# A change to a kernel

A Trainium2 kernel in raw Bass. Each change is traced through the code before it is run; then its result is given, and at the end why.

## The inputs

From the reference program:

~~~python
D_MODEL = 1024
BATCH = 1
SEQ = 512
DEPTH = 1
DEC_BATCH = 8
DEC_SEQ = 1
PAST_LEN = 4096
PAGE_SIZE = 128
D_A = D_MODEL
D_B = D_MODEL
N_MEM = 256
N_XHEADS = 4
D_XHEAD = D_MODEL // N_XHEADS
D_X = N_XHEADS * D_XHEAD
N_BRANCH = 3
K_A = 3
K_B = 31
D_FF = -(-8 * D_MODEL // (3 * 256)) * 256
SPLIT_SIZES = (D_A, D_A, D_A, D_B, D_B, D_X, N_BRANCH * D_MODEL)
D_IN = sum(SPLIT_SIZES)
EPS = 1e-6
kernel_name = "gated_branch_conv_xattn_decoder_step"
_drawn_inputs = setup_inputs
def setup_inputs(seed: int = 0) -> dict:
    key = jax.random.key(seed)
    ks = jax.random.split(key, 32)
    f32 = jnp.float32
    def nrm(k, shape, scale):
        return jax.random.normal(k, shape, f32) * scale
    def gain(k, shape):
        return 1.0 + 0.05 * jax.random.normal(k, shape, f32)
    L = DEPTH
    return {
        "x_prompt": nrm(ks[0], (BATCH, SEQ, D_MODEL), 1.0),
        "x_sample": nrm(ks[1], (DEC_BATCH, DEC_SEQ, D_MODEL), 1.0),
        "mem_prompt": nrm(ks[2], (BATCH, N_MEM, D_MODEL), 1.0),
        "cache_mem_k": nrm(ks[3], (L, DEC_BATCH, N_MEM, N_XHEADS, D_XHEAD), 1.0),
        "cache_mem_v": nrm(ks[4], (L, DEC_BATCH, N_MEM, N_XHEADS, D_XHEAD), 1.0),
        "state_conv_a": nrm(ks[5], (L, DEC_BATCH, K_A - 1, D_A), 1.0),
        "state_conv_b": nrm(ks[6], (L, DEC_BATCH, K_B - 1, D_B), 1.0),
        "norm_mix": gain(ks[7], (L, D_MODEL)),
        "w_in": nrm(ks[8], (L, D_MODEL, D_IN), D_MODEL ** -0.5),
        "b_gate": nrm(ks[9], (L, N_BRANCH * D_MODEL), 0.1),
        "conv_a_w": nrm(ks[10], (L, K_A, D_A), K_A ** -0.5),
        "w_out_a": nrm(ks[11], (L, D_A, D_MODEL), D_A ** -0.5),
        "conv_b_w": nrm(ks[12], (L, K_B, D_B), K_B ** -0.5),
        "conv_b_bias": nrm(ks[13], (L, D_B), 0.1),
        "ln_b_g": gain(ks[14], (L, D_B)),
        "ln_b_b": nrm(ks[15], (L, D_B), 0.1),
        "w_out_b": nrm(ks[16], (L, D_B, D_MODEL), D_B ** -0.5),
        "norm_mem": gain(ks[17], (L, D_MODEL)),
        "w_k": nrm(ks[18], (L, D_MODEL, N_XHEADS, D_XHEAD), D_MODEL ** -0.5),
        "w_v": nrm(ks[19], (L, D_MODEL, N_XHEADS, D_XHEAD), D_MODEL ** -0.5),
        "w_out_x": nrm(ks[20], (L, D_X, D_MODEL), D_X ** -0.5),
        "w_o": nrm(ks[21], (L, D_MODEL, D_MODEL), D_MODEL ** -0.5),
        "norm_ffn": gain(ks[22], (L, D_MODEL)),
        "w_ff_gate": nrm(ks[23], (L, D_MODEL, D_FF), D_MODEL ** -0.5),
        "w_ff_up": nrm(ks[24], (L, D_MODEL, D_FF), D_MODEL ** -0.5),
        "w_ff_down": nrm(ks[25], (L, D_FF, D_MODEL), D_FF ** -0.5),
        "norm_final": gain(ks[26], (D_MODEL,)),
    }
def setup_inputs(seed=0):
    import zlib
    import numpy as np
    out = dict(_drawn_inputs(seed))
    spreads = {}
    factors = {'ln_b_g': 3.178}
    for name, (base, spread) in spreads.items():
        noise = np.random.default_rng([zlib.crc32(name.encode()), seed]).standard_normal(out[name].shape)
        drawn = base * np.exp(spread * noise) if base else spread * noise
        out[name] = __import__('jax').numpy.asarray(drawn.astype(out[name].dtype))
    for name, factor in factors.items():
        out[name] = (out[name] * factor).astype(out[name].dtype)
    return out
~~~

## The kernel

This version passes the check below. Parts that the changes do not touch are left out, as marked.

~~~python
# ... lines 1 to 3 stand in the diff
from concourse import mybir
P = 128
D = 1024
KT = D // P
TP, TS = 512, 8
TOK = TP + TS
HALF = TOK // 2
N_MEM, NH, DH = 256, 4, 256
K_A, K_B = 3, 31
D_FF = 2816
FT = D_FF // P
CW = 256
HK = KT // 2
EPS = 1e-6
BATCHES = ((0, 2), (2, 4), (4, 7))
PAD = K_B - 1
SLOT = PAD + TOK
# ... lines 21 to 28 stand in the diff
    T, n = {}, 0
    def use(name, count=1):
# ... lines 31 to 43 stand in the diff
        if h:
            use(f"pt{h - 1}")
        use(f"q{h}1")
        if h == 0:
            use("btail")
        if h:
# ... lines 50 to 76 left out
def decoder_step(nc, x_prompt, x_sample, mem_prompt, cache_mem_k, cache_mem_v, state_conv_a,
# ... lines 78 to 83 left out
    T = number_uses()
# ... lines 85 to 87 left out
    wk = chunks(w_k[0].rearrange("d h e -> d (h e)"))
# ... lines 89 to 95 left out
    xs_dram = x_sample.rearrange("s t d -> (s t) d")
    sa_dram = state_conv_a[0].rearrange("s j d -> (s j) d")
    sb_dram = state_conv_b[0].rearrange("s j d -> (s j) d")
    SB_ROWS = TS * PAD // 2
# ... lines 100 to 103 left out
    def at(name, shape, dt, off):
        size = 4 * int(np.prod(shape[1:]))
        used[name] = off + size
        return nc.alloc_sbuf_tensor_at(name, shape, dt, offset=base + off)
# ... lines 108 to 110 left out
    ACTV = KT * TOK
# ... lines 112 to 115 left out
    o_h = o_mg + 4 * ACTV
    o_sm = o_h + 4 * ACTV
    w_raw = at("w_raw", [P, 2, KT, CW], f32, o_raw)
    w_h = at("w_h", [P, 2, KT, CW], f32r, o_wh)
# ... lines 120 to 124 left out
    xn = [part(b, 0) for b in (big_h, big_l)]
    br = [part(b, 1) for b in (big_h, big_l)]
    zb = [part(b, 2) for b in (big_h, big_l)]
    mn = [part(b, 1, KT * N_MEM, N_MEM) for b in (big_h, big_l)]
    kT = [part(b, 2, KT * N_MEM, N_MEM) for b in (big_h, big_l)]
    vM = [part(b, 2, 2 * D, D, KT * N_MEM) for b in (big_h, big_l)]
# ... lines 131 to 133 left out
    x_st = at("x_st", [P, 4, D], f32, o_p2h)
    nrm_2 = at("nrm_2", [P, KT, P], f32, o_p2h)
    xs_st = at("xs_st", [TS, D], f32, o_p2l)
    hsum = at("hsum", [P, TOK], f32, o_p2l + 4 * D)
    tail = 4 * FT * TOK
    rms = at("rms", [P, TOK], f32, o_bh + tail)
    sgf = at("sgf", [P, 2, TOK], f32, o_bl + tail)
    ubyb = at("ubyb", [P, KT + 1, SLOT], f32, o_ub)
    merged = at("merged", [P, KT, TOK], f32, o_mg)
    yA = at("yA", [P, KT, TOK], f32, o_h)
    sgB = at("sgB", [P, KT, TOK], f32, o_h)
# ... lines 145 to 152 stand in the diff
    k_st = at("k_st", [P, 2 * TS, DH], f32, o_mg)
    v_st = at("v_st", [P, 2, TS, DH], f32, o_mg)
    uao = at("uao", [TS + 2, D], f32, o_p2h)
    hg = [at(f"hg_{n}", [P, KT, TOK], f32r, o_ub + 4 * ACTV * i) for i, n in enumerate("hl")]
    y_st = at("y_st", [P, 4, D], f32, o_ub)
    ys_st = at("ys_st", [TS, D], f32, o_ub + 16 * D)
    gfin = at("gfin", [P, D], f32, o_ub + 20 * D)
    junk = at("junk", [P, D], f32, o_ub + 24 * D)
    o = o_sm
    sg = at("sg", [P, 2, SG], f32, o)
    p_f = at("p_f", [P, 4, N_MEM], f32, o)
    nrm_t = at("nrm_t", [P, KT, P], f32, o)
    ubo = at("ubo", [PAD + TS, D], f32, o)
    o = align(o + 8 * SG)
    qs_hl = [at(f"qs_{n}", [TS, DH], f32r, o + 4 * DH * i) for i, n in enumerate("hl")]
# ... lines 168 to 170 left out
    prm = at("prm", [P, KT, R_ALL], f32, o)
# ... lines 172 to 191 left out
    ss, rs_, mx, nb, rsum, rrec = (st[:, a:b] for a, b in ((0, 8), (8, 16), (16, 20), (20, 24), (24, 28), (28, 32)))
# ... lines 193 to 195 left out
    junk_norm = at("junk_norm", [P, D], f32, o_bh + 4 * (ACTV + KT * N_MEM))
    def flat(t):
        return t[:, :, :].rearrange("p a b -> p (a b)")
    prm_f, ubyb_f, merged_f, yA_f = flat(prm), flat(ubyb), flat(merged), flat(yA)
    def param(tile, row):
        if isinstance(tile, int):
            return prm[:, tile, row:row + 1]
        return prm_f[:, bass.ds(tile * R_ALL + row, 1)]
    ctx = ExitStack()
    with ctx:
        acc = [ctx.enter_context(nc.psum_tensor(f"acc{n}", [P, 2, 512], f32)) for n in range(4)]
        def sem(name):
            return ctx.enter_context(nc.semaphore(name))
        acc_done = sem("acc_done")
        acc_read = sem("acc_read")
        w_loaded = [sem("w_loaded0"), sem("w_loaded1")]
        w_hi = sem("w_hi")
# ... lines 213 to 219 stand in the diff
        stats_clear = sem("stats_clear")
        table_loaded = sem("table_loaded")
        refined = sem("refined")
        sumsq = sem("sumsq")
        meansq = sem("meansq")
        rootsq = sem("rootsq")
        row_scaled = sem("row_scaled")
# ... lines 227 to 232 stand in the diff
        pads = sem("pads")
        b_sig = sem("b_sig")
        ubo_stored = sem("ubo_stored")
        q_hi = sem("q_hi")
        at_hi = sem("at_hi")
        at_exp = sem("at_exp")
# ... lines 239 to 287 left out
        stored = sem("stored")
# ... lines 289 to 299 left out
        def f(ap):
            return ap.bitcast(f32)
        @block.sync
        def _(sp):
            def load(c, slot, src, col, k0=0, kn=KT):
                if isinstance(c, int) and c < C_B + 2:
                    if c >= 2:
                        sp.wait_ge(kv_w_lo, 2 * c - 2)
                else:
# ... lines 309 to 334 stand in the diff
                        src, col = sources[j % 2]
                        load((i, 4, c0 + j), j % 2, src, i * (2 * CW) + (col + (j // 2) * CW))
            for j in range(8):
                load(C_B + j, j % 2, win, (COL_BV if j % 2 else COL_BG) + j // 2 * CW)
            for j in range(4):
                load(C_Q + j, j % 2, win, COL_Q + j * CW)
            pairs(C_CX, 2, ((win, COL_AC), (win, COL_AX)))
            for j in range(8):
                load(C_X + j, j % 2, *((wox, j // 2 * CW) if j % 2 else (win, COL_GATE + BR_X * D + j // 2 * CW)))
            for j in range(4):
                load(C_BA + j, j % 2, win, COL_AB + j * CW)
            for j in range(8):
                load(C_A + j, j % 2, *((woa, j // 2 * CW) if j % 2 else (win, COL_GATE + BR_A * D + j // 2 * CW)))
            for j in range(4):
                load(C_GB + j, j % 2, win, COL_GATE + BR_B * D + j * CW)
            for j in range(4):
# ... lines 351 to 356 stand in the diff
            for p in range(4):
                for g, (k0, kn) in enumerate(((0, 8), (8, 8), (16, 6))):
                    load(C_D + 3 * p + g, (3 * p + g) % 2, wfd, p * CW, k0, kn)
            sp.wait_ge(stored, 16 * 2)
            for s in range(2):
                sp.wait_ge(kv_stored[s], 16 * 4)
            sp.wait_ge(ubo_stored, 32)
            sp.wait_ge(uao_stored, 32)
            sp.wait_ge(y_out, 16 * 5)
        @block.gpsimd
        def _(pool):
            nc.gpsimd.memset(ident[:, :], 0.0).then_inc(ident_made, 1)
            nc.gpsimd.memset(ones[:, 0:4], 1.0 / D).then_inc(const_made, 1)
# ... lines 370 to 376 left out
            for c in range(C_B):
                for s in range(2):
                    ks = slice(s * HK, (s + 1) * HK)
                    pool.wait_ge(w_hi, 2 * c + s + 1)
                    nc.gpsimd.tensor_tensor(w_l[:, c % 2, ks, :], w_raw[:, c % 2, ks, :], f(w_h[:, c % 2, ks, :]),
                                            ALU.subtract).then_inc(kv_w_lo, 1)
# ... lines 383 to 388 left out
        def _(act):
            def done(use):
                act.wait_ge(acc_done, use + 1)
            def hi_part(slot, negative=True):
                for s in range(2):
                    ks = slice(s * HK, (s + 1) * HK)
                    nc.scalar.activation(w_h[:, slot, ks, :], w_raw[:, slot, ks, :], ACT.Copy).then_inc(w_hi, 1)
                if negative:
                    nc.scalar.activation(w_l[:, slot, :, :], w_raw[:, slot, :, :], ACT.Copy, scale=-1.0) \
                        .then_inc(w_neg, 1)
            def split(c, slot, last_use=None):
                act.wait_ge(w_loaded[slot], (c // 2 + 1) * 16)
                if last_use is not None:
                    done(last_use)
                hi_part(slot, c >= C_B)
            def split_in_loop(i, per_body, c0, j, last_use):
                act.wait_ge(w_loaded[j % 2], i * (8 * per_body) + 16 * ((c0 + j) // 2 + 1))
                done(last_use)
# ... lines 407 to 446 stand in the diff
                if 1 <= c <= NH:
                    use = T[f"kt{c - 1}"]
                    done(use)
                    nc.scalar.activation(kT[0][:, 2 * (c - 1):2 * c, :], acc[use % 4][:, :, 0:N_MEM],
                                         ACT.Copy).then_inc(kv_hi, 1)
# ... lines 452 to 460 stand in the diff
                    u0 = i * 8 + (T["b"] + 4 * p)
                    split_in_loop(i, 4, C_B, 2 * p + 1, u0 - 1)
                    for j in range(2):
                        done(u0 + j)
                        act.wait_ge(acc_read, u0)
# ... lines 466 to 468 left out
            def probs_t(h):
                use = T[f"pt{h}"]
                done(use)
                nc.scalar.activation(pt_hl[0][:, :, :], acc[use % 4][:, :, :], ACT.Copy).then_inc(at_hi, 1)
            def out_t(h):
                use = T[f"o{h}"]
                done(use)
                nc.scalar.activation(br[0][:, 2 * h:2 * h + 2, 0:TP], acc[use % 4][:, :, :], ACT.Copy) \
# ... lines 477 to 482 stand in the diff
                if h and j == 0:
                    done(T[f"s{h - 1}"])
                nc.scalar.activation(two(q_hl[0][:, j, :]), halves(use), ACT.Copy).then_inc(q_hi, 1)
            for h in range(NH):
                split(C_Q + h + 1, (h + 1) % 2, T["b"] + 15 if h == 0 else T[f"q{h - 1}1"])
# ... lines 488 to 491 left out
                if h == 0:
                    act.wait_ge(acc_read, T["btail"] + 1)
                    act.dma_start(conv_b_prompt[0, 0], ubo[0:PAD, :]).then_inc(ubo_stored, 16)
                    act.dma_start(conv_b_sample[0, :, PAD - 1, :], ubo[PAD:PAD + TS, :]).then_inc(ubo_stored, 16)
# ... lines 496 to 499 left out
                nc.scalar.activation(qs_hl[0][:, :], acc[use % 4][0:TS, 0, 0:DH], ACT.Copy).then_inc(at_hi, 1)
# ... lines 501 to 508 left out
                for t in range(4):
                    nc.scalar.activation(p_f[:, t, :], acc[use % 4][:, t // 2, (t % 2) * N_MEM:(t % 2 + 1) * N_MEM],
                                         ACT.Exp, bias=nb[:, t:t + 1], scale=DH ** -0.5,
                                         accum_out=rsum[:, t:t + 1]).then_inc(at_exp, 1)
# ... lines 513 to 519 left out
            def c_copy(n, use):
                done(use)
                nc.scalar.activation(two(sg[:, n, 2:SG]), halves(use), ACT.Copy).then_inc(c_copied, 1)
# ... lines 523 to 532 left out
            nc.scalar.activation(p32[:, :], acc[use % 4][0:NH * TS, 0, 0:N_MEM], ACT.Exp, bias=nb32,
                                 scale=DH ** -0.5, accum_out=rsum32).then_inc(ss_exp, 1)
            act.wait_ge(acc_read, T["qb31"] + 1)
            load_v(1)
            for q in range(8):
# ... lines 538 to 547 left out
                nc.scalar.activation(br[0][:, 2 * h:2 * h + 2, TP + 4 * n:TP + 4 * n + 4],
                                     acc[use % 4][:, 0, 0:8].rearrange("p (e s) -> p e s", e=2),
                                     ACT.Copy).then_inc(v_hi, 1)
                if q + 2 < 8:
                    load_v(q + 2)
            def gate_stage(t0, c0, row, sig):
                with act.Fori(0, 2) as i:
                    for p in range(2):
                        u0 = i * 8 + (t0 + 4 * p)
                        split_in_loop(i, 4, c0, 2 * p + 1, u0 - 1)
                        for j in range(2):
                            done(u0 + j)
                            act.wait_ge(acc_read, u0)
                            nc.scalar.activation(two(sg[:, j, 2:SG]), halves(t0 + 4 * p + j), ACT.Sigmoid,
                                                 bias=param(i * 4 + (2 * p + j), row)).then_inc(sig, 1)
# ... lines 563 to 565 left out
            for n in range(KT):
# ... lines 567 to 569 left out
                nc.scalar.activation(br[0][:, n, :], yA[:, n, :], ACT.Copy).then_inc(ba_hi, 1)
            act.wait_ge(acc_read, T["ctail"] + 1)
            act.dma_start(conv_a_prompt[0, 0], uao[0:2, :]).then_inc(uao_stored, 16)
            act.dma_start(conv_a_sample[0, :, 1, :], uao[2:2 + TS, :]).then_inc(uao_stored, 16)
            gate_stage(T["a"], C_A, R_BG + BR_A, a_sig)
            def gate_b(n, use):
# ... lines 576 to 580 left out
                nc.scalar.activation(two(sgB[:, n, :]), halves(use), ACT.Sigmoid,
                                     bias=prm[:, n, R_BG + BR_B:R_BG + BR_B + 1]).then_inc(gb_sig, 1)
# ... lines 583 to 593 left out
            def z_hi_part(k):
# ... lines 595 to 597 left out
                nc.scalar.activation(zb[0][:, k, :], ubyb[:, k, 0:TOK], ACT.Copy).then_inc(z_hi, 1)
# ... lines 599 to 610 left out
            nc.scalar.activation(two(sg[:, 1, 0:TOK]), halves(gb + 5), ACT.Sqrt, bias=eps).then_inc(ln_root, 1)
# ... lines 612 to 621 left out
            for n in range(KT):
# ... lines 623 to 625 left out
                nc.scalar.activation(br[0][:, n, :], merged[:, n, :], ACT.Copy).then_inc(m_hi, 1)
            done(T["ob"] + 7)
            for t in range(4):
                act.dma_start(x_st[:, t, :], x_prompt[0, t * P:(t + 1) * P, :]).then_inc(x_again, 16)
            act.dma_start(xs_st[:, :], xs_dram).then_inc(x_again, 16)
            for n in range(KT):
# ... lines 632 to 640 left out
                nc.scalar.activation(two(hg[0][:, n, :]), halves(use), ACT.Copy,
                                     scale=prm[:, n, R_FFN:R_FFN + 1]).then_inc(h_hi, 1)
            def middle(i, u_gate, u_up, root=False):
                split_next(i, 1, u_gate - 1)
                if root:
                    done(T["r"])
                    nc.scalar.activation(two(rms[:, :]), halves(T["r"]), ACT.Sqrt, bias=eps).then_inc(r_root, 1)
# ... lines 648 to 651 left out
                for j in range(2):
                    act.wait_ge(acc_read, u_up + (1 + j))
                    nc.scalar.activation(mid_f[0][:, bass.ds(i * (2 * TOK) + j * TOK, TOK)], sg[:, j, 0:TOK],
                                         ACT.Copy).then_inc(f_hi, 1)
# ... lines 656 to 664 left out
            for c in range(C_D + 1, C_END):
# ... lines 666 to 672 left out
                act.wait_ge(w_loaded[c % 2], (c // 2 + 1) * 16)
# ... lines 674 to 676 left out
            for part_n, (a, b, read) in enumerate(y_cols):
                act.wait_ge(acc_read, read)
                for t in range(5):
                    src = y_st[:, t, a:b] if t < 4 else ys_st[:, a:b]
                    rows = P if t < 4 else TS
                    if n:
                        act.wait_ge(y_sq, n)
                    nc.scalar.activation(junk[0:rows, 0:b - a], src, ACT.Square,
                                         accum_out=ssy[0:rows, 5 * part_n + t:5 * part_n + t + 1]).then_inc(y_sq, 1)
                    n += 1
                if part_n == 0:
                    nc.scalar.activation(t_[:, 0:1], t_[:, 1:2], ACT.Sqrt).then_inc(table_loaded, 1)
            act.wait_ge(y_step, 2)
            nc.scalar.activation(rfin[:, :], ssy[:, 0:5], ACT.Sqrt).then_inc(y_root, 1)
# ... lines 691 to 697 left out
        def _(dve):
            V = nc.vector
            def done(use):
                dve.wait_ge(acc_done, use + 1)
            dve.wait_ge(stats_clear, 1)
            steps = 0
            def step(ins):
                nonlocal steps
                ins.then_inc(refined, 1)
                steps += 1
                dve.wait_ge(refined, steps)
            def refine(v, root, t, r):
                step(V.reciprocal(r, root))
                step(V.tensor_tensor(t, r, r, ALU.mult))
# ... lines 712 to 738 stand in the diff
                done(use)
                V.tensor_tensor(buf[:, :, 0:rows], blocks(use, rows),
                                prm[:, :, gain_row:gain_row + 1].broadcast_to([P, KT, rows]),
                                ALU.mult).then_inc(acc_read, 1)
            def norm_lo(dst, cols, rows, buf):
                nonlocal lo_count
                lo_count += 1
                dve.wait_ge(nrm_hi, lo_count)
                V.tensor_tensor(dst[1][:, :, cols], buf[:, :, 0:rows], f(dst[0][:, :, cols]),
                                ALU.subtract).then_inc(nrm_lo, 1)
            bufs = (nrm_t, nrm_2)
            for n in range(2):
# ... lines 751 to 785 stand in the diff
                w = prm[:, :, row:row + taps].rearrange("p k (s j) -> p k s j", s=1) \
                    .broadcast_to([P, KT, samples, taps])
                if c > 5:
                    dve.wait_ge(state_sum, c - 5)
                else:
                    dve.wait_ge(nrm_lo, lo_count)
                V.tensor_tensor(prod, blocks(use, samples * taps).rearrange("p k (s j) -> p k s j", j=taps), w,
                                ALU.mult).then_inc(acc_read, 1)
# ... lines 794 to 799 stand in the diff
            V.memset(ubyb[:, 1:KT + 1, 0:PAD], 0.0).then_inc(pads, 1)
            def conv(tile, steps):
                y = ubyb_f[:, bass.ds(tile * SLOT, TP)]
                for k in steps:
                    if not isinstance(tile, int) or tile or k:
                        dve.wait_ge(cv_step, tile * K_B + min(k, K_B))
                    if k == K_B:
                        V.scalar_tensor_tensor(
                            ubyb_f[:, bass.ds(tile * SLOT + TP, TS)], ubyb_f[:, bass.ds(tile * SLOT + (SLOT + PAD + TP), TS)],
                            param(tile, R_CB + K_B - 1), flat(ysb)[:, bass.ds(tile * TS, TS)], ALU.mult, ALU.add) \
                            .then_inc(cs_step, 1)
                        continue
                    u = ubyb_f[:, bass.ds(tile * SLOT + (SLOT + k), TP)]
                    w = param(tile, R_CB + k)
                    if k == 0:
                        ins = V.tensor_scalar(y, u, w, param(tile, R_CBIAS), ALU.mult, ALU.add)
                    else:
                        ins = V.scalar_tensor_tensor(y, u, w, y, ALU.mult, ALU.add)
                    ins.then_inc(cv_step, 1)
# ... lines 819 to 821 left out
            for i in range(2):
                for p in range(2):
# ... lines 824 to 834 left out
                    for j in range(2):
                        n = 4 * i + 2 * p + j
                        done(u0 + 2 + j)
                        V.tensor_tensor(two(ubyb[:, n + 1, PAD:SLOT]), halves(u0 + 2 + j), two(sg[:, j, 2:SG]),
                                        ALU.mult).then_inc(acc_read, 1 if j else 3)
            conv(1, range(29, K_B))
            dve.wait_ge(acc_read, T["b"] + 16)
            hi_count = 0
            def lo_part(use, dst, src, release=1):
# ... lines 844 to 846 left out
                dve.wait_ge(at_hi, hi_count)
                ins = V.tensor_tensor(dst[1], src, f(dst[0]), ALU.subtract)
                if release:
                    ins.then_inc(acc_read, release)
            def q_lo(h, j):
# ... lines 852 to 855 left out
                V.tensor_tensor(two(q_hl[1][:, j, :]), halves(use), two(f(q_hl[0][:, j, :])),
                                ALU.subtract).then_inc(acc_read, 1)
# ... lines 858 to 863 left out
            def sample_scores(h, u):
# ... lines 865 to 867 left out
                for s in range(4):
                    for m in range(2):
                        a = (4 * u + s) * 2 + m
                        col = (4 * u + s) * NH + h
                        ins = V.scalar_tensor_tensor(
# ... lines 873 to 875 left out
            def score_max(h):
# ... lines 877 to 881 left out
                V.tensor_scalar(nb[:, :], mx[:, :], -(DH ** -0.5), None, ALU.mult).then_inc(at_max, 1)
            def normalise(h, release):
# ... lines 884 to 886 left out
                V.tensor_tensor(p_f[:, :, :], p_f[:, :, :],
                                rrec[:, :].rearrange("p (t m) -> p t m", m=1).broadcast_to([P, 4, N_MEM]),
                                ALU.mult).then_inc(acc_read, release)
            taps = (0, 14, 20, 25, 25)
            for h in range(NH):
# ... lines 892 to 898 left out
                if h == 0:
                    done(T["btail"])
                    V.tensor_copy(ubo[:, :].rearrange("p (b c) -> p b c", b=2),
                                  acc[T["btail"] % 4][0:PAD + TS, :, :]).then_inc(acc_read, 1)
# ... lines 903 to 938 left out
            with dve.Fori(0, 2) as i:
                for p in range(2):
                    u0 = i * 12 + (T["cx"] + 6 * p)
                    def piece(n, use, static, release):
                        done(use)
                        dve.wait_ge(v_hi, i * 4 + (2 * p + n + 1))
                        cols = slice(TP + 4 * n, TP + 4 * n + 4)
# ... lines 946 to 1019 left out
            for k in range(KT):
                ins = V.tensor_tensor(two(ubyb[:, k, 0:TOK]), two(ubyb[:, k, 0:TOK]), halves(gb), ALU.subtract)
# ... lines 1022 to 1068 left out
            for n in range(KT):
# ... lines 1070 to 1078 left out
                V.scalar_tensor_tensor(two(hg[1][:, n, :]), halves(use), param(n, R_FFN), two(f(hg[0][:, n, :])),
                                       ALU.mult, ALU.subtract).then_inc(acc_read, 1)
            def middle(i, u_gate, u_up, gate, up, release):
# ... lines 1082 to 1086 left out
                for j in range(2):
                    dve.wait_ge(f_sig, i * 2 + (j + 1))
                    V.tensor_tensor(sg[:, j, 0:TOK], sg[:, j, 0:TOK], sgf[:, j, :], ALU.mult).then_inc(f_step, 1)
                for j in range(2):
                    dve.wait_ge(f_step, i * 4 + (j + 1))
                    V.tensor_tensor(sg[:, j, 0:TOK], sg[:, j, 0:TOK], rms[:, :], ALU.mult).then_inc(f_step, 1)
# ... lines 1093 to 1097 left out
                for j in range(2):
                    dve.wait_ge(f_hi, i * 2 + (j + 1))
                    cols = bass.ds(i * (2 * TOK) + j * TOK, TOK)
# ... lines 1101 to 1110 left out
            def rows_out(p):
                for j in range(2):
                    use = T[f"y{p}"] + j
                    cols = slice((2 * p + j) * P, (2 * p + j + 1) * P)
                    done(use)
                    V.tensor_copy(y_st[:, :, cols], acc[use % 4][:, 0, :].rearrange("p (t c) -> p t c", c=P))
                    V.tensor_copy(ys_st[:, cols], acc[use % 4][0:TS, 1, 0:P]).then_inc(acc_read, 1)
# ... lines 1118 to 1128 left out
            V.tensor_scalar(ssy[:, 0:5], rfin[:, :], 1.0 / D, EPS, ALU.mult, ALU.add).then_inc(y_step, 1)
# ... lines 1130 to 1133 left out
            for t in range(5):
                rows = P if t < 4 else TS
# ... lines 1136 to 1139 left out
        def _(pe):
            M = nc.tensor
            def free(use):
                if not isinstance(use, int) or use >= 4:
                    pe.wait_ge(acc_read, use - 3)
            def flip(out, src):
                rows = src.shape[0]
                return M.transpose(out, src, ident[0:rows, 0:rows])
            def flip8(use, src, rows):
                for k in range(KT):
                    last = flip(acc[use % 4][:, k // 4, (k % 4) * P:(k % 4) * P + rows], src[0:rows, k * P:(k + 1) * P])
                last.then_inc(acc_done, 1)
            def flip8_back(use, src, cols, count):
                for k in range(KT):
                    last = flip(acc[use % 4][0:count, k // 4, (k % 4) * P:(k % 4 + 1) * P], src(k)[:, cols])
                last.then_inc(acc_done, 1)
            def tile_hi(slot, j, use, x, k_at=0, ks=KT, start=True, first_half=None, ready=None,
                        beside=None):
                out = acc[use % 4]
                cols = slice(j * P, (j + 1) * P)
                for k in range(ks):
                    if ready is not None:
                        pe.wait_ge(ready[0], ready[1] + k + 1)
                    if first_half is not None and k % HK == 0:
                        pe.wait_ge(w_hi, first_half(k // HK))
# ... lines 1165 to 1172 left out
            def tile_lo(slot, j, use, x, k_at=0, ks=KT, stop=True, loaded=None):
                out = acc[use % 4]
                cols = slice(j * P, (j + 1) * P)
                if loaded is not None:
                    pe.wait_ge(w_rest[slot], turn(loaded) * 16)
                for k in range(ks):
                    for b in range(2):
                        last = M.matmul(out[:, b, 0:HALF], w_l[:, slot, k, cols],
# ... lines 1181 to 1186 left out
            def chunk(c, slot, use, static, x, ready=None):
                def halves_of(s):
                    if isinstance(c, int):
                        return c * 2 + (s + 1)
                    return c[0] * (2 * c[1]) + (2 * c[2] + s + 1)
                for j in range(2):
                    free(use + j)
                    tile_hi(slot, j, static + j, x, ready=None if j else ready,
                            first_half=None if j else halves_of)
# ... lines 1196 to 1219 stand in the diff
                        if m == 0 and k % HK == 0:
                            pe.wait_ge(kv_w_lo, 2 * c + k // HK + 1)
                        last = M.matmul(acc[use % 4][:, m, 0:CW], mn[0][:, k, rows], w_l[:, c % 2, k, :],
                                        start=False, stop=k == KT - 1)
                last.then_inc(acc_done, 1)
                if 1 <= c <= NH:
                    use = T[f"kt{c - 1}"]
                    free(use)
                    pe.wait_ge(acc_read, T[f"kv{c - 1}"] + 1)
                    for e in range(2):
                        for m in range(2):
# ... lines 1231 to 1243 stand in the diff
                    for j in range(4):
                        if j == 1 and ready is not None:
                            pe.wait_ge(*ready)
                        chunk((i, 4, c0 + j), j % 2, i * 8 + (t0 + 2 * j), t0 + 2 * j, xs[j % 2])
            pairs(T["b"], C_B, (xn, xn))
            def q_tile(h, j):
                use = T[f"q{h}{j}"]
                free(use)
                tile(h % 2, j, use, xn, c=None if j else C_Q + h).then_inc(acc_done, 1)
            def probs_t(h):
                use = T[f"pt{h}"]
                free(use)
                pe.wait_ge(acc_read, T[f"s{h}"] + 1)
                for t in range(4):
                    for m in range(2):
                        last = flip(acc[use % 4][:, m, t * P:(t + 1) * P], p_f[:, t, m * P:(m + 1) * P])
                last.then_inc(acc_done, 1)
            def sample_rows(h, u):
# ... lines 1262 to 1264 left out
                for s in range(4):
                    row = ident_r[:, 4 * u + s:4 * u + s + 1].broadcast_to([TS, P])
# ... lines 1267 to 1269 left out
                last.then_inc(acc_done, 1)
            def out_t(h):
                use = T[f"o{h}"]
                free(use)
                if h == 0:
                    pe.wait_ge(kv_lo, 4)
                pe.wait_ge(acc_read, T[f"pt{h}"] + 1)
                for e in range(2):
                    for m in range(2):
                        cols = slice(h * DH + e * P, h * DH + (e + 1) * P)
# ... lines 1280 to 1282 left out
                last.then_inc(acc_done, 1)
            for h in range(NH):
# ... lines 1285 to 1302 left out
                last.then_inc(acc_done, 1)
# ... lines 1304 to 1311 left out
                last.then_inc(acc_done, 1)
            free(T["c0"])
            tile(0, 0, T["c0"], xn, c=C_CX).then_inc(acc_done, 1)
# ... lines 1315 to 1317 left out
            tile(0, 1, T["c1"], xn).then_inc(acc_done, 1)
# ... lines 1319 to 1325 left out
            last.then_inc(acc_done, 1)
# ... lines 1327 to 1331 left out
            last.then_inc(acc_done, 1)
            pe.wait_ge(ss_step, 4)
            for q in range(8):
# ... lines 1335 to 1348 left out
                if q == 1:
                    def beside(k):
                        for n in ((), (), (), (0, 1), (2, 3), (4, 5), (6, 7))[k]:
                            last = piece_0(n)
                            if n == KT - 1:
                                last.then_inc(acc_done, 1)
                    tile(half, 0, u0, xn, c=C_CX + q, beside=beside).then_inc(acc_done, 1)
                else:
                    tile(half, 0, u0, xn, c=C_CX + q).then_inc(acc_done, 1)
# ... lines 1358 to 1387 left out
            for c in range(4):
# ... lines 1389 to 1399 left out
                for j in range(2):
                    use = T["wo"] + 2 * c + j
                    cols = slice((2 * c + j) * P, (2 * c + j + 1) * P)
# ... lines 1403 to 1466 left out
    for i, shape in enumerate(_OUTS):
# ... lines 1468 to 1471 left out
~~~

## The check

Each version is built for the chip and then run in the instruction-level simulator with its race detector on. The run must end, and the outputs must be finite and agree with the reference within bounds. A version can fail by a data race, a semaphore race, a deadlock, NaN or inf, wrong values, a read of memory that it has not written, or a refusal by the build. The simulator fills memory that was never written with NaN and refuses most reads of bytes that still belong to an earlier tile. The race detector takes semaphore waits and drains, with what follows from them, as order. Queue order serves between TensorE's matmuls and transposes, except in the row-tile case below; on another engine it does not order a compute instruction's write after an earlier compute instruction's read, whatever the distance. It also counts as data races, when nothing orders them, two engines on one PSUM bank and 32-partition quadrant, reads included; two matmuls from different row tiles of one tiling mode into one bank and quadrant; and two Pool instructions in which different Q7 cores both read or both write the same 16 partitions, the cores being counted from each operand's start partition. A wait on an engine's compute instruction covers its earlier compute instructions. Most reads of SBUF or PSUM bytes last written under another tensor's name are refused, padding included.

## Change 1, to the kernel above

~~~diff
--- before.py
+++ after.py
@@ -1,3 +1,4 @@
+import itertools
 from contextlib import ExitStack
 import numpy as np
 import concourse.bass as bass
@@ -21,8 +22,9 @@
 SG = 2 + TOK
 COL_AB, COL_AC, COL_AX, COL_BV, COL_BG, COL_Q, COL_GATE = (n * D for n in range(7))
 BR_A, BR_B, BR_X = range(3)
-(R_MEM, R_MIX, R_BG, R_CA, R_CB, R_CBIAS, R_LNG, R_LNB, R_FFN, R_ALL) = (
-    0, 1, 2, 5, 8, 39, 40, 41, 42, 43)
+(R_MIX, R_BG, R_CA, R_CB, R_CBIAS, R_LNG, R_LNB, R_FFN, R_MEM, R_ALL) = (
+    0, 1, 4, 7, 38, 39, 40, 41, 42, 43)
+R_ROWS = R_MEM
 C_KV, C_B, C_Q, C_CX, C_X, C_BA, C_A, C_GB, C_OB, C_WO, C_F, C_D, C_END = (
     0, 8, 16, 20, 28, 36, 40, 48, 52, 56, 60, 82, 94)
 def number_uses():
@@ -31,13 +33,17 @@
         nonlocal n
         T[name] = n
         n += count
-    use("param")
+    use("gm")
     use("mem", 2)
     for c in range(8):
         use(f"kv{c}")
         if 1 <= c <= NH:
             use(f"kt{c - 1}")
-        use(f"prep{c}")
+        if c == 0:
+            use("param")
+        else:
+            use(f"prep{c - 1}")
+    use("prep7")
     use("b", 16)
     for h in range(NH):
         use(f"q{h}0")
@@ -145,8 +151,9 @@
     h_sb = at("h_sb", [P, KT, TOK], f32, o_h)
     stage = [at(f"stage{n}", [P, D], f32, o_ub + 4 * D * n if n < 8 else o_h + 4 * D * (n - 6))
              for n in range(10)]
-    prow = at("prow", [R_ALL, D], f32, o_h)
+    prow = at("prow", [R_ROWS, D], f32, o_h)
     kv_f = at("kv_f", [P, 2, 2, CW], f32, o_h + 4 * D)
+    gm_row = at("gm_row", [KT, P], f32, o_h + 8 * D)
     q_hl = [at(f"q_{n}", [P, 2, TOK], f32r, o_h + 8 * TOK * i) for i, n in enumerate("hl")]
     pt_hl = [at(f"pt_{n}", [P, 2, TP], f32r, o_h + 16 * TOK + 8 * TP * i) for i, n in enumerate("hl")]
     p32 = at("p32", [NH * TS, N_MEM], f32, o_h)
@@ -213,7 +220,9 @@
         w_neg = sem("w_neg")
         kv_w_lo = sem("kv_w_lo")
         w_rest = [sem("w_rest0"), sem("w_rest1")]
+        w_first = sem("w_first")
         row_in = [sem(f"row_in{n}") for n in range(10)]
+        gm_in = sem("gm_in")
         prow_in = sem("prow_in")
         const_made = sem("const_made")
         ident_made = sem("ident_made")
@@ -227,6 +236,7 @@
         nrm_hi = sem("nrm_hi")
         nrm_lo = sem("nrm_lo")
         kv_hi = sem("kv_hi")
+        mv_hi = sem("mv_hi")
         kv_lo = sem("kv_lo")
         kv_stored = [sem("kv_stored0"), sem("kv_stored1")]
         state_sum = sem("state_sum")
@@ -309,26 +319,28 @@
                     sp.wait_ge(w_rest[slot], turn(c) * 16 - 16)
                 sp.dma_start(w_raw[:, slot, 0:kn, :], src[:, k0:k0 + kn, bass.ds(col, CW)]) \
                     .then_inc(w_loaded[slot], 16)
-            for n in range(2):
-                sp.dma_start(stage[n][:, :], mem_prompt[0, n * P:(n + 1) * P, :]).then_inc(row_in[n], 16)
-            sp.dma_start(prow[R_CB:R_CB + K_B, :], conv_b_w[0]).then_inc(prow_in, 16)
-            sp.dma_start(prow[R_CA:R_CA + K_A, :], conv_a_w[0]).then_inc(prow_in, 16)
-            sp.dma_start(prow[R_BG:R_BG + 3, :], b_gate[0].rearrange("(b d) -> b d", d=D)).then_inc(prow_in, 16)
-            sp.dma_start(prow[R_LNG:R_LNG + 1, :], ln_b_g).then_inc(prow_in, 16)
-            sp.dma_start(prow[R_LNB:R_LNB + 1, :], ln_b_b).then_inc(prow_in, 16)
-            load(0, 0, wk, 0)
+            def rows(n, src):
+                count = src.shape[0]
+                sp.dma_start(stage[n][0:count, :], src).then_inc(row_in[n], 16)
+            def x_rows(n):
+                rows(2 + n, x_prompt[0, n * P:(n + 1) * P, :])
+            rows(0, mem_prompt[0, 0:P, :])
+            sp.dma_start(w_raw[:, 0, 0:HK, :], wk[:, 0:HK, 0:CW]).then_inc(w_first, 16)
+            rows(1, mem_prompt[0, P:2 * P, :])
+            sp.dma_start(w_raw[:, 0, HK:KT, :], wk[:, HK:KT, 0:CW]).then_inc(w_loaded[0], 16)
             load(1, 1, wk, CW)
-            for n in range(4):
-                sp.dma_start(stage[2 + n][:, :], x_prompt[0, n * P:(n + 1) * P, :]).then_inc(row_in[2 + n], 16)
-            sp.dma_start(stage[6][0:TS, :], xs_dram).then_inc(row_in[6], 16)
-            for n in range(2):
-                sp.dma_start(stage[7 + n][0:SB_ROWS, :], sb_dram[n * SB_ROWS:(n + 1) * SB_ROWS, :]) \
-                    .then_inc(row_in[7 + n], 16)
-            sp.dma_start(stage[9][0:2 * TS, :], sa_dram).then_inc(row_in[9], 16)
+            x_rows(0)
+            x_rows(1)
             for c in range(2, 8):
                 load(c, c % 2, wk if c < 4 else wv, (c % 4) * CW)
-            sp.dma_start(conv_b_sample[0, :, 0:PAD - 1, :], state_conv_b[0, :, 1:PAD, :]).then_inc(stored, 16)
-            sp.dma_start(conv_a_sample[0, :, 0:1, :], state_conv_a[0, :, 1:2, :]).then_inc(stored, 16)
+                if c < 4:
+                    x_rows(c)
+                if c == 3:
+                    rows(6, xs_dram)
+                elif 4 <= c < 6:
+                    rows(c + 3, sb_dram[(c - 4) * SB_ROWS:(c - 3) * SB_ROWS, :])
+                elif c == 6:
+                    rows(9, sa_dram)
             def pairs(c0, bodies, sources):
                 with sp.Fori(0, bodies) as i:
                     for j in range(4):
@@ -351,6 +363,8 @@
                 load(C_OB + j, j % 2, wob, j * CW)
             for j in range(4):
                 load(C_WO + j, j % 2, wo, j * CW)
+            sp.dma_start(conv_b_sample[0, :, 0:PAD - 1, :], state_conv_b[0, :, 1:PAD, :]).then_inc(stored, 16)
+            sp.dma_start(conv_a_sample[0, :, 0:1, :], state_conv_a[0, :, 1:2, :]).then_inc(stored, 16)
             with sp.Fori(0, FT // 2) as i:
                 load((i, 2, C_F), 0, wfg, i * CW)
                 load((i, 2, C_F + 1), 1, wfu, i * CW)
@@ -407,40 +421,47 @@
                 hi_part(j % 2)
             act.wait_ge(stats_clear, 1)
             nc.scalar.activation(rfin[:, 0:1], rfin[:, 0:1], ACT.Sqrt).then_inc(table_loaded, 1)
-            for w, row in ((norm_mem, R_MEM), (norm_mix, R_MIX), (norm_ffn, R_FFN),
-                           (conv_b_bias, R_CBIAS)):
-                act.dma_start(prow[row:row + 1, :], w).then_inc(prow_in, 16)
+            act.dma_start(gm_row[:, :], norm_mem.rearrange("a (k p) -> (a k) p", p=P)).then_inc(gm_in, 16)
+            for w, row, count in ((norm_mix, R_MIX, 1), (conv_b_w[0], R_CB, K_B), (conv_a_w[0], R_CA, K_A),
+                                  (b_gate[0].rearrange("(b d) -> b d", d=D), R_BG, 3), (ln_b_g, R_LNG, 1),
+                                  (ln_b_b, R_LNB, 1), (norm_ffn, R_FFN, 1), (conv_b_bias, R_CBIAS, 1)):
+                act.dma_start(prow[row:row + count, :], w).then_inc(prow_in, 16)
             def squares(n, rows):
                 act.wait_ge(row_in[n], 16)
                 act.wait_ge(sumsq, n)
                 nc.scalar.activation(junk_norm[0:rows, :], stage[n][0:rows, :], ACT.Square,
                                      accum_out=ss[0:rows, n:n + 1]).then_inc(sumsq, 1)
-            act.wait_ge(meansq, 1)
-            nc.scalar.activation(rs_[:, 0:2], ss[:, 0:2], ACT.Sqrt).then_inc(rootsq, 1)
             def norm_tile(use, dst, cols, rows, src=nrm_t):
                 act.wait_ge(acc_read, use + 1)
                 nc.scalar.activation(dst[:, :, cols], src[:, :, 0:rows], ACT.Copy).then_inc(nrm_hi, 1)
-            split(0, 0)
+            act.wait_ge(w_first, 16)
+            nc.scalar.activation(w_h[:, 0, 0:HK, :], w_raw[:, 0, 0:HK, :], ACT.Copy).then_inc(w_hi, 1)
             norm_tile(T["mem"], mn[0], slice(0, P), P)
+            act.wait_ge(w_loaded[0], 16)
+            nc.scalar.activation(w_h[:, 0, HK:KT, :], w_raw[:, 0, HK:KT, :], ACT.Copy).then_inc(w_hi, 1)
             norm_tile(T["mem"] + 1, mn[0], slice(P, 2 * P), P, nrm_2)
+            act.wait_ge(meansq, 1)
+            nc.scalar.activation(rs_[:, 0:2], ss[:, 0:2], ACT.Sqrt).then_inc(rootsq, 1)
             split(1, 1)
-            for batch, (a, b) in enumerate(BATCHES[1:]):
+            def root(batch, a, b):
                 for n in range(a, b):
                     squares(n, TS if n == 6 else P)
-                act.wait_ge(meansq, batch + 2)
+                act.wait_ge(meansq, batch + 1)
                 nc.scalar.activation(rs_[:, a:b], ss[:, a:b], ACT.Sqrt).then_inc(rootsq, 1)
+            root(1, *BATCHES[1])
             for c in range(8):
                 use = T[f"kv{c}"]
                 if c >= 1:
                     split(c + 1, (c + 1) % 2, T[f"kv{c - 1}"])
-                    if c < 6:
-                        rows = P if c < 5 else TS
-                        norm_tile(T[f"prep{c - 1}"], xn[0], slice((c - 1) * P, (c - 1) * P + rows), rows)
+                    if 2 <= c < 7:
+                        rows = P if c < 6 else TS
+                        norm_tile(T[f"prep{c - 2}"], xn[0], slice((c - 2) * P, (c - 2) * P + rows), rows)
+                    if c == 3:
+                        root(2, *BATCHES[2])
+                act.wait_ge(acc_read, use + 1)
                 if c >= 4:
-                    done(use)
-                    nc.scalar.activation(vM[0][:, :, (c - 4) * CW:(c - 3) * CW], acc[use % 4][:, :, 0:CW],
-                                         ACT.Copy).then_inc(kv_hi, 1)
-                act.wait_ge(acc_read, use + 1)
+                    nc.scalar.activation(vM[0][:, :, (c - 4) * CW:(c - 3) * CW], kv_f[:, c % 2, :, :],
+                                         ACT.Copy).then_inc(mv_hi, 1)
                 dst = kout if c < 4 else vout
                 act.dma_start(dst[:, :, (c % 4) * CW:(c % 4 + 1) * CW], kv_f[:, c % 2, :, :]) \
                     .then_inc(kv_stored[c % 2], 16)
@@ -452,9 +473,6 @@
             def load_k(h, u):
                 act.dma_start(k_st[:, u * TS:(u + 1) * TS, :], kcache[:, u * TS:(u + 1) * TS, h * DH:(h + 1) * DH]) \
                     .then_inc(k_loaded[u], 16)
-            act.wait_ge(acc_read, T["b"])
-            for u in range(2):
-                load_k(0, u)
             act.wait_ge(state_sum, 3)
             with act.Fori(0, 2) as i:
                 for p in range(2):
@@ -477,6 +495,8 @@
                     .then_inc(at_hi, 1)
             for s in range(2):
                 act.wait_ge(kv_stored[s], 16 * 4)
+            for u in range(2):
+                load_k(0, u)
             def q_part(h, j):
                 use = T[f"q{h}{j}"]
                 done(use)
@@ -712,27 +732,20 @@
                 step(V.tensor_tensor(t, t, v, ALU.mult))
                 step(V.tensor_scalar(t, t, -0.5, 1.5, ALU.mult, ALU.add))
                 step(V.tensor_tensor(r, r, t, ALU.mult))
-            for n in range(2):
-                dve.wait_ge(row_in[n], 16)
-                if n:
-                    dve.wait_ge(sumsq, 1)
-                V.scalar_tensor_tensor(junk_norm[:, :], stage[n][:, :], 1.0, stage[n][:, :], ALU.mult, ALU.mult,
-                                       accum_out=ss[:, n:n + 1]).then_inc(sumsq, 1)
             def norm_rows(batch, a, b):
                 dve.wait_ge(sumsq, b)
                 V.tensor_scalar(ss[:, a:b], ss[:, a:b], 1.0 / D, EPS, ALU.mult, ALU.add).then_inc(meansq, 1)
                 dve.wait_ge(meansq, batch + 1)
                 dve.wait_ge(rootsq, batch + 1)
                 refine(ss[:, a:b], rs_[:, a:b], t_[:, a:b], rs_[:, a:b])
-                for n in range(a, b):
+                for n in range(max(a, 2), b):
                     rows = TS if n == 6 else P
                     V.tensor_scalar(stage[n][0:rows, :], stage[n][0:rows, :], rs_[0:rows, n:n + 1], None,
                                     ALU.mult).then_inc(row_scaled, 1)
             def blocks(use, rows):
                 return acc[use % 4][:, :, :].rearrange("p b (k r) -> p (b k) r", r=P)[:, :, 0:rows]
-            norm_rows(0, *BATCHES[0])
-            done(T["param"])
-            V.tensor_copy(prm[:, :, :], blocks(T["param"], R_ALL)).then_inc(acc_read, 1)
+            done(T["gm"])
+            V.tensor_copy(prm[:, :, R_MEM], acc[T["gm"] % 4][:, 0, 0:KT]).then_inc(acc_read, 1)
             dve.wait_ge(acc_read, 1)
             lo_count = 0
             def norm_gain(use, gain_row, rows, buf):
@@ -751,35 +764,21 @@
                 norm_gain(T["mem"] + n, R_MEM, P, bufs[n])
             for n in range(2):
                 norm_lo(mn, slice(n * P, (n + 1) * P), P, bufs[n])
-            for batch in (1, 2):
-                norm_rows(batch, *BATCHES[batch])
-            hi_count = 0
-            for c in range(8):
-                use = T[f"kv{c}"]
-                done(use)
-                if c >= 4:
-                    hi_count += 1
-                    dve.wait_ge(kv_hi, hi_count)
-                    cols = slice((c - 4) * CW, (c - 3) * CW)
-                    V.tensor_tensor(vM[1][:, :, cols], acc[use % 4][:, :, 0:CW], f(vM[0][:, :, cols]),
-                                    ALU.subtract).then_inc(kv_lo, 1)
-                if c >= 2:
-                    dve.wait_ge(kv_stored[c % 2], 16 * (c // 2))
-                V.tensor_copy(kv_f[:, c % 2, :, :], acc[use % 4][:, :, 0:CW]).then_inc(acc_read, 1)
-                if 1 <= c <= NH:
-                    use = T[f"kt{c - 1}"]
-                    done(use)
-                    hi_count += 1
-                    dve.wait_ge(kv_hi, hi_count)
-                    V.tensor_tensor(kT[1][:, 2 * c - 2:2 * c, :], acc[use % 4][:, :, 0:N_MEM],
-                                    f(kT[0][:, 2 * c - 2:2 * c, :]), ALU.subtract).then_inc(acc_read, 1)
+            for n in range(2):
+                if n:
+                    dve.wait_ge(sumsq, 1)
+                V.scalar_tensor_tensor(junk_norm[:, :], stage[n][:, :], 1.0, stage[n][:, :], ALU.mult, ALU.mult,
+                                       accum_out=ss[:, n:n + 1]).then_inc(sumsq, 1)
+            norm_rows(0, *BATCHES[0])
+            def prep(c):
+                nonlocal lo_count
                 use = T[f"prep{c}"]
                 if c < 5:
                     rows = P if c < 4 else TS
                     dve.wait_ge(nrm_lo, lo_count)
                     norm_gain(use, R_MIX, rows, nrm_t)
                     norm_lo(xn, slice(c * P, c * P + rows), rows, nrm_t)
-                    continue
+                    return
                 done(use)
                 taps, row, samples = (PAD, R_CB, TS // 2) if c < 7 else (K_A - 1, R_CA, TS)
                 prod = nrm_t[:, :, 0:samples * taps].rearrange("p k (s j) -> p k s j", j=taps)
@@ -794,6 +793,36 @@
                 dve.wait_ge(acc_read, use + 1)
                 dst = ysb[:, :, (c - 5) * samples:(c - 4) * samples] if c < 7 else ysa[:, :, :]
                 V.tensor_reduce(dst, prod, AX.X, ALU.add).then_inc(state_sum, 1)
+            for c in range(8):
+                use = T[f"kv{c}"]
+                done(use)
+                if c >= 2:
+                    dve.wait_ge(kv_stored[c % 2], 16 * (c // 2))
+                for m in range(2):
+                    ins = V.tensor_scalar(kv_f[:, c % 2, m, :], acc[use % 4][:, m, 0:CW], rs_[:, m:m + 1], None,
+                                          ALU.mult)
+                ins.then_inc(acc_read, 1)
+                if 1 <= c <= NH:
+                    use = T[f"kt{c - 1}"]
+                    done(use)
+                    dve.wait_ge(kv_hi, c)
+                    V.tensor_tensor(kT[1][:, 2 * c - 2:2 * c, :], acc[use % 4][:, :, 0:N_MEM],
+                                    f(kT[0][:, 2 * c - 2:2 * c, :]), ALU.subtract).then_inc(acc_read, 1)
+                if c == 0:
+                    done(T["param"])
+                    V.tensor_copy(prm[:, :, 0:R_ROWS], blocks(T["param"], R_ROWS)).then_inc(acc_read, 1)
+                    dve.wait_ge(acc_read, T["param"] + 1)
+                    norm_rows(1, *BATCHES[1])
+                else:
+                    prep(c - 1)
+                if c == 2:
+                    norm_rows(2, *BATCHES[2])
+                if c >= 4:
+                    dve.wait_ge(mv_hi, c - 3)
+                    cols = slice((c - 4) * CW, (c - 3) * CW)
+                    V.tensor_tensor(vM[1][:, :, cols], kv_f[:, c % 2, :, :], f(vM[0][:, :, cols]),
+                                    ALU.subtract).then_inc(kv_lo, 1)
+            prep(7)
             dve.wait_ge(state_sum, 3)
             V.tensor_tensor(ysb[:, :, :], ysb[:, :, :],
                             prm[:, :, R_CBIAS:R_CBIAS + 1].broadcast_to([P, KT, TS]), ALU.add).then_inc(state_sum, 1)
@@ -1196,24 +1225,31 @@
                 for j in range(2):
                     tile_lo(slot, j, static + j, x, loaded=None if j else c).then_inc(acc_done, 1)
             pe.wait_ge(ident_made, 3)
-            pe.wait_ge(prow_in, 16 * 9)
-            flip8(T["param"], prow, R_ALL)
+            pe.wait_ge(gm_in, 16)
+            flip(acc[T["gm"] % 4][:, 0, 0:KT], gm_row[:, :]).then_inc(acc_done, 1)
             for n in range(2):
-                pe.wait_ge(row_scaled, n + 1)
+                pe.wait_ge(row_in[n], 16)
                 flip8(T["mem"] + n, stage[n], P)
+            def prep(c):
+                use = T[f"prep{c}"]
+                free(use)
+                if c < 5:
+                    pe.wait_ge(row_scaled, c + 1)
+                else:
+                    pe.wait_ge(row_in[c + 2], 16)
+                flip8(use, stage[c + 2], (P, P, P, P, TS, SB_ROWS, SB_ROWS, 2 * TS)[c])
             for c in range(8):
                 use = T[f"kv{c}"]
                 free(use)
                 for m in range(2):
-                    if c == 0:
-                        pe.wait_ge(nrm_lo, m + 1)
                     rows = slice(m * P, (m + 1) * P)
-                    for k in range(KT):
-                        if m == 0 and k % HK == 0:
+                    for n, k in itertools.product(range(2), range(KT)):
+                        if c == 0 and k == 0:
+                            pe.wait_ge(nrm_lo if n else nrm_hi, m + 1)
+                        if m == 0 and n == 0 and k % HK == 0:
                             pe.wait_ge(w_hi, 2 * c + k // HK + 1)
-                        for n in range(2):
-                            M.matmul(acc[use % 4][:, m, 0:CW], mn[n][:, k, rows], w_h[:, c % 2, k, :],
-                                     start=k == 0 and n == 0, stop=False)
+                        M.matmul(acc[use % 4][:, m, 0:CW], mn[n][:, k, rows], w_h[:, c % 2, k, :],
+                                 start=k == 0 and n == 0, stop=False)
                 for m in range(2):
                     rows = slice(m * P, (m + 1) * P)
                     for k in range(KT):
@@ -1231,13 +1267,13 @@
                             last = flip(acc[use % 4][:, e, m * P:(m + 1) * P],
                                         kv_f[:, (c - 1) % 2, m, e * P:(e + 1) * P])
                     last.then_inc(acc_done, 1)
-                use = T[f"prep{c}"]
-                free(use)
-                if c < 5:
-                    pe.wait_ge(row_scaled, c + 3)
+                if c == 0:
+                    free(T["param"])
+                    pe.wait_ge(prow_in, 16 * 8)
+                    flip8(T["param"], prow, R_ROWS)
                 else:
-                    pe.wait_ge(row_in[c + 2], 16)
-                flip8(use, stage[c + 2], (P, P, P, P, TS, SB_ROWS, SB_ROWS, 2 * TS)[c])
+                    prep(c - 1)
+            prep(7)
             pe.wait_ge(nrm_lo, 7)
             def pairs(t0, c0, xs, ready=None):
                 with pe.Fori(0, 2) as i:
~~~

### Trace

1. Hunks in order.
 - `itertools` is imported.
 - Parameter rows are renumbered, with `R_MEM` = 42 and `R_ROWS` = 42.
 - Uses: `gm` comes first, `param` follows kv0, and each prep lags by one chunk.
 - SBUF: `prow` has 42 rows, and `gm_row` is new at `o_h + 8 * D`.
 - Semaphores `w_first`, `gm_in` and `mv_hi` are new.
 - SP: chunk 0 comes in halves, row loads are interleaved, and `prow` loads leave. The state copies move behind the C_WO loads.
 - ACT: it issues the `prow` loads, splits chunk 0 in halves, runs `root`, and takes `vM[0]` from `kv_f`. `load_k(0, u)` is later.
 - DVE: sums of squares follow the mem norm, `kv_f` is scaled by `rs_`, and `prep` is a function.
 - PE: new order, with product loops n then k.

2. Rows. R_MIX 0, R_BG 1-3, R_CA 4-6, R_CB 7-37, R_CBIAS 38, R_LNG 39, R_LNB 40, R_FFN 41. These are 42 rows from eight DMAs (1, 31, 3, 3, 1, 1, 1, 1), matching `pe.wait_ge(prow_in, 16 * 8)`. Column 42 comes from `flip(acc[...][:, 0, 0:KT], gm_row[:, :])`: an [8,128] source gives [128,8], and entry (p,k) is norm_mem[128k+p], the layout that `norm_gain` needs. Its read is behind `dve.wait_ge(acc_read, 1)`. The later copy writes only 0:42 and is waited on with `T["param"] + 1`.

3. Use numbers: gm 0, mem 1-2, kv0 3, param 4, kv1 5, kt0 6, prep0 7, kv2 8, kt1 9, prep1 10, kv3 11, kt2 12, prep2 13, kv4 14, kt3 15, prep3 16, kv5 17, prep4 18, kv6 19, prep5 20, kv7 21, prep6 22, prep7 23, b 24. PE emits that order. DVE increments `acc_read` once each in that order: kv, kt, then param or prep(c-1), with prep(7) last. The shift of b from 23 to 24 rotates the acc tiles. Printed accesses use `% 4` of the static number, and loop bodies advance by 4, 8 or 12, so tiles stay aligned. `free(param)` needs acc_read 1, and `free(23)` needs 20. No bank is shared by a reader and the next writer.

4. Does `gm_row` overlap something? `kv_f` covers `o_h`+4096..8191, and `gm_row` covers 8192..8703. `stage[8]` is at `o_h + 4 * D * 2`, which is 8192, so they overlap. `stage[8]` is loaded by `rows(8, ...)` after `load(5, ...)`, which waited `kv_w_lo` >= 8. The eighth increment needs `w_hi` 8, from `split(3, 1, T["kv1"])`, which waits for kv1 on PE, later than the flip of `gm_row`. The write is ordered after the read. `stage[8]` is then read only in the 120 rows that its DMA wrote.

5. Chunk 0. `w_first` covers 0:HK and `w_loaded[0]` = 16 the rest. ACT raises `w_hi` 1 and 2 after each wait. Pool follows `w_hi`, so both halves are landed for it. Chunk 2's load waits `kv_w_lo` 2, so its increments cannot meet the wait for 16. Then `split(2)` wants 32 and `split(8)` wants 80 = five loads. These agree.

6. Is the missing scale right? `mn` is now mem times gain without the row factor. The kv output has memory tokens on partitions, so `rs_[:, m:m + 1]` per half is the same product. kT (through the flip of `kv_f`) and `vM` (from `kv_f`) are both scaled. `norm_rows(0)` precedes the loop, and each `step` waits for its result, so `rs_` is finished. `range(max(a, 2), b)` is empty for batch 0, so `row_scaled` counts stages 2-6, and `prep` waits c+1 = 1..5.

7. DVE reads `stage[0]` and `stage[1]` with no `row_in` wait. `norm_gain` waited for the mem flips, and PE waited for `row_in` before them. `junk_norm` writes are separated by `sumsq` 1, and ACT's `squares(2)` waits `sumsq` 2.

8. Deadlock, start. ACT: half split, norm_tile mem 0 (acc_read 2), half split, norm_tile mem 1 (acc_read 3), meansq 1, root, split 1, then root(1). DVE gives acc_read 1-3, gets `nrm_hi` 1-2, gives nrm_lo 2, sumsq 2 and meansq 1. PE kv0 needs nrm_hi/nrm_lo 2 and kv_w_lo 2, all earlier. DVE then does kv0, param and norm_rows(1); ACT's root(1) provides sumsq 4 and gets meansq 2. PE param needs `prow_in`, issued earlier by ACT. This closes.

9. Middle trip. DVE c=2: kv2, kt1 (`kv_hi` 2 from ACT c=2), then prep(1), whose `norm_lo` wants the norm_tile of ACT c=3. ACT c=3 first does split(4) (done kv2), then norm_tile(prep1), then root(2), whose meansq 3 comes from DVE's `norm_rows(2)` directly after prep(1). ACT has not yet asked for kv3. Rows 5 and 6 follow load(3), which needs kv_w_lo 4, from chunk 1, split before the loop. PE prep(2) waits row_scaled 3, which follows. No cycle.

10. Later trips. DVE c=4: kv4, kt3 with kv_hi 4, prep(3) needing ACT c=5's norm_tile, then mv_hi 1. ACT c=4 gave mv_hi after acc_read kv4, and split(6) in c=5 needs kv4 done and load 6 (kv_w_lo 10, from chunk 4). Last: DVE c=5 prep(4) uses ACT c=6, the last norm_tile, with TS rows. c=7: kv7, prep(6), mv_hi 4, then prep(7). All provided.

11. Is `kv_f` rewritten while still read? ACT's copy for c=4 is covered by DVE's `mv_hi` wait before c=6, and the DMA by `kv_stored`. DVE's own subtract at c=4 reads slot 0, and queue order does not protect that read. At c=5 prep(4)'s `norm_gain` raises acc_read, ACT waits for it, gives nrm_hi 7, and DVE waits for that in `norm_lo`; this covers the subtract. For the c=5 subtract, prep(5) in trip 6 runs `dve.wait_ge(acc_read, use + 1)` before slot 1 is rewritten at c=7. PE's kt reads end before DVE's `done(kt)`.

12. `nrm_2` shares bytes with `kT[0]`. ACT first writes kT in c=1 after acc_read kv1+1, behind DVE's mem `norm_lo`; its own read of `nrm_2` is behind nrm_hi. `nrm_t` reuse in prep waits nrm_lo or state_sum. `sg` over `nrm_t` in ACT is behind state_sum 3, given by prep 5, 6, 7.

13. Dropping `act.wait_ge(acc_read, T["b"])`: `load_k` writes over stages 5-7, but is now issued after the b loop, whose waits `acc_read, u0` with u0 >= 24 cover all preps. `q_hl` over `kv_f` still follows kv_stored 64, and DVE's last subtract is behind those acc_read counts. PE's `kv_lo` 4 implies every `mv_hi`. Any waiter on `kv_hi` in left-out lines cannot be checked.

14. PE kv accumulation: per m one bank, start only at n=0, k=0, and stop at the lo part's last k. Trip 0 waits nrm_hi m+1, then nrm_lo m+1; `w_hi` is waited in m=0, n=0 for both k halves. The moved state copies touch rows disjoint from the other stores and are still waited with `stored` 32.

15. New operands are legal: DVE takes one PSUM tensor and an SBUF [P,1] scalar with fp32 output; ACT reads SBUF. Names such as `rows`, `root` and `prep` are local, and `hi_count = 0` still precedes its later use.

16. No fault found. The riskiest accesses are `gm_row` under `stage[8]`, closed by the `kv_w_lo` wait of load(5), and the `kv_f` rewrite after DVE's own subtract, closed by the nrm_hi and acc_read waits. The forecast is a pass, with the remaining doubt in left-out lines.

Verdict before the run: it passes the check (chance of passing: 88 in 100).

### Result

The version passed the check. It also gave the right result on a Trainium2 chip.

## Why change 1 passed

A near version failed with a data race:

~~~text
PsumBankConflict: PSUM bank conflict (core 0): DVE READ(acc3) and the earlier Activation READ(acc3) both use PSUM bank 6, partitions 0-31, and nothing orders them: the earlier instruction is Activation instruction #45 and engine DVE is only synchronized with Activation instructions through #43.
Prior Instruction I-627 : ACT Activation wait:S[acc_done]>=16 out=[dt.float32r@big_h_52_set+9856:[[12480, 128], [1, 512]]] in=[dt.float32@acc3_set:[[1024, 128], [512, 2], [1, 256]], 0, 1, 0] func=ActivationFunctionType.Copy  update:S[kv_hi]++1
[cut]
~~~

From that version to this one:

~~~diff
--- before.py
+++ after.py
@@ -237,4 +237,5 @@
         nrm_lo = sem("nrm_lo")
         kv_hi = sem("kv_hi")
+        mv_hi = sem("mv_hi")
         kv_lo = sem("kv_lo")
         kv_stored = [sem("kv_stored0"), sem("kv_stored1")]
@@ -461,5 +462,5 @@
                 if c >= 4:
                     nc.scalar.activation(vM[0][:, :, (c - 4) * CW:(c - 3) * CW], kv_f[:, c % 2, :, :],
-                                         ACT.Copy).then_inc(kv_hi, 1)
+                                         ACT.Copy).then_inc(mv_hi, 1)
                 dst = kout if c < 4 else vout
                 act.dma_start(dst[:, :, (c % 4) * CW:(c % 4 + 1) * CW], kv_f[:, c % 2, :, :]) \
@@ -770,5 +771,4 @@
                                        accum_out=ss[:, n:n + 1]).then_inc(sumsq, 1)
             norm_rows(0, *BATCHES[0])
-            hi_count = 0
             def prep(c):
                 nonlocal lo_count
@@ -806,6 +806,5 @@
                     use = T[f"kt{c - 1}"]
                     done(use)
-                    hi_count += 1
-                    dve.wait_ge(kv_hi, hi_count)
+                    dve.wait_ge(kv_hi, c)
                     V.tensor_tensor(kT[1][:, 2 * c - 2:2 * c, :], acc[use % 4][:, :, 0:N_MEM],
                                     f(kT[0][:, 2 * c - 2:2 * c, :]), ALU.subtract).then_inc(acc_read, 1)
@@ -820,6 +819,5 @@
                     norm_rows(2, *BATCHES[2])
                 if c >= 4:
-                    hi_count += 1
-                    dve.wait_ge(kv_hi, hi_count)
+                    dve.wait_ge(mv_hi, c - 3)
                     cols = slice((c - 4) * CW, (c - 3) * CW)
                     V.tensor_tensor(vM[1][:, :, cols], kv_f[:, c % 2, :, :], f(vM[0][:, :, cols]),
~~~

The easiest place to break is trip c = 4, where ACT makes two high parts. It writes `vM[0]` from `kv_f` first, then `kT[0]` from `acc[use % 4]` for kt3.

DVE takes them in the other order: kt3 first, then `prep(3)`, then the `vM[1]` subtract. The passing version counts them apart. `dve.wait_ge(kv_hi, c)` with c = 4 can only be met by the fourth kT copy, and `dve.wait_ge(mv_hi, c - 3)` by the first vM copy.

In the near version both copies raised `kv_hi`. After three kT copies the vM copy made it 4, so DVE's `hi_count` of 4 at kt3 was met before ACT read the tile. The message fits: the unordered ACT read has `wait:S[acc_done]>=16`, which is use 15, kt3, and 15 % 4 = 3 gives acc3. It raises `kv_hi`, and DVE is synchronized only through #43, likely the vM copy, while the read is #45.

The deciding rule is in the check and in the message: two engines on one PSUM bank and quadrant need an order, reads included. The Trainium skill's PSUM page also measures read against read as a collision. The kernel before the change shared `kv_hi` safely, because there DVE waited for the vM copy before the kT copy, in ACT's order.

The trace in hindsight. The forecast was right. Step 10 comes closest: it gives "kt3 with kv_hi 4" and then `mv_hi` 1, the correct values. It never says that ACT raises the vM count before the kT count in trip 4, nor that one shared semaphore would let DVE through early. The riskiest accesses in step 16, `gm_row` and the `kv_f` rewrite, are closed soundly but are not the place the near run points to.

No printed line contradicts a step. Step 13's "stages 5-7" rests on the left-out value of `o_mg`: `ubyb` takes 9 * 550 * 4 = 19800 bytes from `o_ub` and `stage[4]` ends at byte 20480, so an `o_mg` directly behind `ubyb` would put the end of stage 4 under `k_st` too, which the same waits cover. Its doubt about other waiters on `kv_hi` rested on left-out lines; the pass shows no fault from them.

To carry over. When a change makes a consumer take two kinds of result in a different order from the producer, check that each wait's count can only be reached by the increment it means, or that each kind has its own semaphore.
